# A change to a kernel

A Trainium2 kernel in Tile for eight cores. Each change is traced through the code before it is run; then its result is given, and at the end why.

## The reference

~~~python
import math
import jax, jax.numpy as jnp
from jax import lax
import numpy as np
D_MODEL = 1024
BATCH = 1
SEQ = 1024
DEPTH = 1
CHUNK = 64
D_MIX = D_MODEL
SB_HEADS = 8
SB_HEAD_DIM = 64
D_SB = SB_HEADS * SB_HEAD_DIM
CONV_GROUPS = 8
D_CONV = D_MIX - D_SB
CONV_WIDTH = 3
Q_BLOCK = 128
D_IN_PROJ = 3 * D_SB + 3 * D_CONV
PEER_HEADS = 8
N_KEYS = 128
N_EXPERTS = N_KEYS * N_KEYS
D_KEY = 256
D_HALF = D_KEY // 2
TOPK_HALF = 16
TOPK = 16
TOKEN_BLOCK = 128
EPS = 1e-6
kernel_name = "hymba_stickbreak_shortconv_peer_block"
def _rmsnorm(x, g):
    x32 = x.astype(jnp.float32)
    inv = lax.rsqrt(jnp.mean(x32 * x32, axis=-1, keepdims=True) + EPS)
    return (x32 * inv).astype(x.dtype) * g
def _stick_breaking(q, k, v):
    seq = q.shape[2]
    scale = 1.0 / math.sqrt(q.shape[-1])
    outs = []
    for i in range(seq // Q_BLOCK):
        q0 = i * Q_BLOCK
        kv_len = q0 + Q_BLOCK
        qb = q[:, :, q0:kv_len].astype(jnp.float32)
        kb = k[:, :, :kv_len].astype(jnp.float32)
        vb = v[:, :, :kv_len]
        z = jnp.einsum('bhqd,bhkd->bhqk', qb, kb) * scale
        t_pos = q0 + jnp.arange(Q_BLOCK)
        s_pos = jnp.arange(kv_len)
        mask = s_pos[None, :] < t_pos[:, None]
        log_beta = jax.nn.log_sigmoid(z)
        log_1m = jnp.where(mask, jax.nn.log_sigmoid(-z), 0.0)
        log_stick = lax.cumsum(log_1m, axis=3, reverse=True) - log_1m
        a = jnp.where(mask, jnp.exp(log_beta + log_stick), 0.0)
        outs.append(jnp.einsum('bhqk,bhkd->bhqd', a.astype(vb.dtype), vb))
    return jnp.concatenate(outs, axis=2)
def _short_conv(xc, b_gate, c_gate, conv_w):
    seq = xc.shape[1]
    u = c_gate * xc
    up = jnp.pad(u, ((0, 0), (CONV_WIDTH - 1, 0), (0, 0)))
    y = sum(conv_w[w] * up[:, w:w + seq] for w in range(CONV_WIDTH))
    return b_gate * y
def _peer(h, w_q, sub_keys, expert_u, expert_v):
    bsz, seq, d = h.shape
    tok = h.reshape(bsz * seq, d)
    q = (tok @ w_q).reshape(-1, PEER_HEADS, D_KEY)
    q1, q2 = q[..., :D_HALF], q[..., D_HALF:]
    s1 = jnp.einsum('thd,kd->thk', q1, sub_keys[0]).astype(jnp.float32)
    s2 = jnp.einsum('thd,kd->thk', q2, sub_keys[1]).astype(jnp.float32)
    v1, i1 = lax.top_k(s1, TOPK_HALF)
    v2, i2 = lax.top_k(s2, TOPK_HALF)
    cand_s = (v1[..., :, None] + v2[..., None, :]).reshape(-1, PEER_HEADS, TOPK_HALF * TOPK_HALF)
    cand_i = (i1[..., :, None] * N_KEYS + i2[..., None, :]).reshape(-1, PEER_HEADS, TOPK_HALF * TOPK_HALF)
    top_s, pos = lax.top_k(cand_s, TOPK)
    idx = jnp.take_along_axis(cand_i, pos, axis=-1)
    gate = jax.nn.softmax(top_s, axis=-1).astype(h.dtype)
    n_blk = tok.shape[0] // TOKEN_BLOCK
    xb = tok.reshape(n_blk, TOKEN_BLOCK, d)
    ib = idx.reshape(n_blk, TOKEN_BLOCK, PEER_HEADS, TOPK)
    gb = gate.reshape(n_blk, TOKEN_BLOCK, PEER_HEADS, TOPK)
    def block_fn(args):
        xt, it, gt = args
        u = expert_u[it]
        vv = expert_v[it]
        act = jax.nn.gelu(jnp.einsum('thkd,td->thk', u, xt), approximate=False)
        return jnp.einsum('thk,thkd->td', gt * act, vv)
    out = lax.map(block_fn, (xb, ib, gb))
    return out.reshape(bsz, seq, d)
def setup_float32(seed: int = 0) -> dict:
    key = jax.random.key(0)
    ks = jax.random.split(key, 16)
    f32 = jnp.float32
    def gain(k, n):
        return (1.0 + 0.02 * jax.random.normal(k, (DEPTH, n))).astype(f32)
    return {
        "x": jax.random.normal(ks[0], (BATCH, SEQ, D_MODEL), f32),
        "norm1_g": gain(ks[1], D_MODEL),
        "w_in": jax.random.normal(ks[2], (DEPTH, D_MODEL, D_IN_PROJ), f32) * D_MODEL ** -0.5,
        "q_norm_g": gain(ks[3], SB_HEAD_DIM),
        "k_norm_g": gain(ks[4], SB_HEAD_DIM),
        "conv_w": jax.random.normal(ks[5], (DEPTH, CONV_WIDTH, D_CONV), f32) * CONV_WIDTH ** -0.5,
        "sb_out_g": gain(ks[6], D_SB),
        "conv_out_g": gain(ks[7], D_CONV),
        "w_out": jax.random.normal(ks[8], (DEPTH, D_MIX, D_MODEL), f32) * D_MIX ** -0.5,
        "norm2_g": gain(ks[9], D_MODEL),
        "peer_w_q": jax.random.normal(ks[10], (DEPTH, D_MODEL, PEER_HEADS * D_KEY), f32) * D_MODEL ** -0.5,
        "peer_sub_keys": jax.random.normal(ks[11], (DEPTH, 2, N_KEYS, D_HALF), f32) * D_HALF ** -0.5,
        "peer_u": jax.random.normal(ks[12], (DEPTH, N_EXPERTS, D_MODEL), f32) * D_MODEL ** -0.5,
        "peer_v": jax.random.normal(ks[13], (DEPTH, N_EXPERTS, D_MODEL), f32) * 0.5,
    }
def reference_float32(x, norm1_g, w_in, q_norm_g, k_norm_g, conv_w, sb_out_g, conv_out_g,
              w_out, norm2_g, peer_w_q, peer_sub_keys, peer_u, peer_v):
    bsz, seq, _ = x.shape
    for l in range(DEPTH):
        h = _rmsnorm(x, norm1_g[l])
        proj = h @ w_in[l]
        q, k, v, xc, b_gate, c_gate = jnp.split(
            proj, [D_SB, 2 * D_SB, 3 * D_SB, 3 * D_SB + D_CONV, 3 * D_SB + 2 * D_CONV], axis=-1)
        q = _rmsnorm(q.reshape(bsz, seq, SB_HEADS, SB_HEAD_DIM), q_norm_g[l]).transpose(0, 2, 1, 3)
        k = _rmsnorm(k.reshape(bsz, seq, SB_HEADS, SB_HEAD_DIM), k_norm_g[l]).transpose(0, 2, 1, 3)
        v = v.reshape(bsz, seq, SB_HEADS, SB_HEAD_DIM).transpose(0, 2, 1, 3)
        sb = _stick_breaking(q, k, v).transpose(0, 2, 1, 3).reshape(bsz, seq, D_SB)
        cv = _short_conv(xc, b_gate, c_gate, conv_w[l])
        mixed = jnp.concatenate([_rmsnorm(sb, sb_out_g[l]), _rmsnorm(cv, conv_out_g[l])], axis=-1)
        x = x + mixed @ w_out[l]
        h2 = _rmsnorm(x, norm2_g[l])
        x = x + _peer(h2, peer_w_q[l], peer_sub_keys[l], peer_u[l], peer_v[l])
    return x
_drawn_inputs = setup_float32
def setup_float32(seed=0):
    import zlib
    import numpy as np
    out = dict(_drawn_inputs(seed))
    spreads = {}
    factors = {'q_norm_g': 11.161,
     'k_norm_g': 15.521,
     'conv_out_g': 2.81,
     'sb_out_g': 5.178,
     'norm2_g': 3.55}
    for name, (base, spread) in spreads.items():
        noise = np.random.default_rng([zlib.crc32(name.encode()), seed]).standard_normal(out[name].shape)
        drawn = base * np.exp(spread * noise) if base else spread * noise
        out[name] = __import__('jax').numpy.asarray(drawn.astype(out[name].dtype))
    for name, factor in factors.items():
        out[name] = (out[name] * factor).astype(out[name].dtype)
    return out
def setup_inputs():
    return {k: jnp.asarray(v).astype(jnp.bfloat16) for k, v in setup_float32(0).items()}
def reference(**inputs):
    out = reference_float32(**{k: v.astype(jnp.float32) for k, v in inputs.items()})
    return jax.tree.map(lambda v: v.astype(jnp.bfloat16), out)
~~~

## The kernel

This version passes the check below. Lines that stand in the diff are not repeated here, as marked.

~~~python
from concourse import mybir, bass
AF = mybir.ActivationFunctionType
OP = mybir.AluOpType
AX = mybir.AxisListType
BF = mybir.dt.bfloat16
F16 = mybir.dt.float16
F32 = mybir.dt.float32
I32 = mybir.dt.int32
GROUPS = [list(range(8))]
EPS = 1e-6
KB = 1024
NH = 2
TH = 512
TO = 64
BIG = 1.0e30
def input_shard_spec():
    cores = ("core_a", "core_b", "hbm")
    return {"peer_u": (None, cores, None), "peer_v": (None, cores, None)}
def kernel(tc, ins, outs):
    nc = tc.nc
    pid = nc.sync.partition_id()
    pida = nc.scalar.partition_id()
    x = ins["x"][0]
    out = outs[0][0]
    E = mybir.EngineType
    big_cm = tc.sbuf_pool(name="big", bufs=1)
    nrm_cm = tc.sbuf_pool(name="nrm", bufs=1)
    ps_cm = tc.psum_pool(name="ps", bufs=8)
    with big_cm as big, nrm_cm as nrm, ps_cm as psp:
        def bt(shape, dt, off, name):
            return big.tile(shape, dt, name=name, offset=off)
        turn = {}
        def rt(shape, dt, offs, name):
            turn[name] = turn.get(name, -1) + 1
            return bt(shape, dt, offs[turn[name] % len(offs)], name)
        def ps(shape=(128, 512), dt=F32, name="b", tag="b"):
            return psp.tile(list(shape), dt, name=name, tag=tag, bufs=3 if tag == "u" else 5)
        def bcast(dst, src, **kw):
            with tc.collective(replica_groups=GROUPS, shared_outs=[dst], sems=1) as cc:
                (r,) = cc.sems
# ... lines 41 to 83 stand in the diff
        nc.vector.memset(blk[:], 0.0)
        nc.vector.memset(blk[0:64, 0:64], 1.0)
        nc.vector.memset(blk[64:128, 64:128], 1.0)
        idb = nrm.tile([128, 128], BF, name="idb")
        nc.gpsimd.affine_select(out=idb[:], in_=ones[:], pattern=[[1, 128]], base=0,
                                channel_multiplier=-1, compare_op=OP.is_equal, fill=0.0)
        tri = nrm.tile([128, 128], BF, name="tri")
        nc.gpsimd.affine_select(out=tri[:], in_=ones[:], pattern=[[-1, 128]], base=0,
                                channel_multiplier=1, compare_op=OP.is_gt, fill=0.0)
        hid = nrm.tile([128, 128], BF, name="hid")
        nc.gpsimd.tensor_tensor(hid[:], tri[:], idb[:], op=OP.add)
        nc.gpsimd.tensor_scalar(hid[:], hid[:], BIG, None, op0=OP.mult)
        idf = nrm.tile([128, 128], F32, name="idf")
        nc.gpsimd.tensor_copy(idf[:], idb[:])
        iot = nrm.tile([128, 128], I32, name="iot")
        nc.gpsimd.iota(iot[:], pattern=[[1, 128]], base=0, channel_multiplier=0)
        iotc = nrm.tile([128, 50], I32, name="iotc")
        segs = []
        off = 0
        for a in range(8):
            nb = 16 // (a + 1)
            segs.append((a, off, nb))
            nc.gpsimd.iota(iotc[:, off:off + nb], pattern=[[1, nb]], base=a * 16, channel_multiplier=0)
            off += nb
        nc.gpsimd.iota(iotc[:, off:off + 8], pattern=[[16, 8]], base=8 * 16, channel_multiplier=0)
        tail_off = off
        iotm = nrm.tile([128, 128, 16], BF, name="iotm")
        nc.gpsimd.tensor_copy(iotm[:], iot[:].unsqueeze(2).to_broadcast([128, 128, 16]))
        sel = nrm.tile([128, 4, 128], BF, name="sel")
        nc.gpsimd.memset(sel[:], 0.0)
        def fill_sel():
            nc.vector.tensor_reduce(out=sel[:, 0, 0:16], in_=idb[:].rearrange("p (r i) -> p i r", i=16), axis=AX.X, op=OP.max)
            for m in range(1, 4):
                nc.vector.tensor_copy(sel[:, m, 32 * m:32 * m + 16], sel[:, 0, 0:16])
        epsc = nrm.tile([128, 1], F32, name="epsc")
        nc.vector.memset(epsc[:], EPS)
        pre = nrm.tile([128, 1], F32, name="pre")
        nc.scalar.activation(pre[:], epsc[:], AF.Sqrt)
        warm = ps(name="warm", tag="u")
        for _ in range(9):
            nc.tensor.matmul(warm[:], ones[:], ones[:, 0:1].to_broadcast([128, 512]), start=True, stop=True)
        g1p = ps([128, 8], BF, "g1p", "u")
        nc.tensor.transpose(g1p[:], g1t[:], idb[0:8, 0:8])
        g1c = nrm.tile([128, 8], F32, name="g1c")
# ... lines 128 to 134 stand in the diff
            with tc.high_priority():
                nc.vector.tensor_scalar(wg[d][:], wraw[:, d].rearrange("p g c -> p (g c)"), g1c[:, d:d + 1], None, op0=OP.mult)
            nc.vector.tensor_tensor(sq[d][:], xT[:, d, :], xT[:, d, :], op=OP.mult)
            if d % 2 == 1:
                nc.vector.tensor_tensor(sq[d][:], sq[d][:], sq[d - 1][:], op=OP.add)
        for n in range(2):
            for d in range(8):
                for g in range(3):
                    nc.tensor.matmul(pj[g][n][:], wg[d][:, g * 128:(g + 1) * 128], xT[:, d, N2[n]],
                                     start=(d == 0), stop=(d == 7))
            for j in range(4):
                for d in range(1, 8, 2):
                    c = n * 512 + j * 128
                    nc.tensor.matmul(pc[n][:, j, 0:1], sq[d][:, c:c + 128], ones[:, 0:1], start=(d == 1), stop=(d == 7))
        gp = ps([128, 28], BF, "gp")
        nc.tensor.transpose(gp[:], gt[:], idb[0:28, 0:28])
# ... lines 151 to 168 stand in the diff
            if n == 0:
# ... lines 170 to 274 stand in the diff
        h2T = [bt([128, 8, 8, TO], BF, (64 + 8 * h) * KB, f"h2T{h}") for h in range(NH)]
        x1n = [bt([128, 1024], F32, (176 + 4 * h) * KB, f"x1n{h}") for h in range(NH)]
# ... lines 277 to 283 stand in the diff
            msq = bt([128, 8, TO], BF, 138 * KB, "msq")
            nc.vector.tensor_tensor(msq[:], mr[:], mr[:], op=OP.mult)
            mp = ps(name="mp", tag=t)
            for r in range(8):
                nc.tensor.matmul(mp[:, :TO], blk[:], msq[:, r, :], start=(r == 0), stop=(r == 7))
            mg = bt([128, 8, TO], F16, 139 * KB, "mg")
            nc.vector.tensor_tensor(mg[:], mr[:], gob[:], op=OP.mult)
            im = nrm.tile([128, TO], F32, name="im")
            nc.scalar.activation(im[:], mp[:, :TO], AF.Sqrt, scale=1.0 / 512, bias=epsc[:])
            nc.vector.reciprocal(im[:], im[:])
            mn = bt([128, 8, TO], F16, 136 * KB, "mn")
            nc.vector.tensor_tensor(mn[:], mg[:], im[:].unsqueeze(1).to_broadcast([128, 8, TO]), op=OP.mult)
            xp = ps([128, 8, TO], F32, name="xp", tag=t)
# ... lines 297 to 302 stand in the diff
            nc.vector.tensor_tensor(xs[:], x1[:], x1[:], op=OP.mult)
            np_ = ps(name="np", tag=t)
            for d in range(8):
                nc.tensor.matmul(np_[:, :TO], ones[:], xs[:, d, :], start=(d == 0), stop=(d == 7))
            xg = bt([128, 8, TO], F32, 112 * KB, "xg")
            nc.vector.tensor_tensor(xg[:], x1[:], gc[:, 0:8].unsqueeze(2).to_broadcast([128, 8, TO]), op=OP.mult)
            iv2 = nrm.tile([128, TO], F32, name="iv2")
            nc.scalar.activation(iv2[:], np_[:, :TO], AF.Sqrt, scale=1.0 / 1024, bias=epsc[:])
            nc.vector.reciprocal(iv2[:], iv2[:])
            ho = bt([128, 8, TO], BF, 143 * KB, "ho")
            nc.vector.tensor_tensor(ho[:], xg[:], iv2[:].unsqueeze(1).to_broadcast([128, 8, TO]), op=OP.mult)
            nc.gpsimd.tensor_copy(x1p[h][:, :, :, 0:16], x1[:].rearrange("p d (m i) -> p d m i", m=4))
            bcast(h2T[h][:], ho[:], repeat="R p a t -> S p R a t")
        def x1_natural(h):
            for n in range(2):
                xt = ps([128, 4, 128], F32, name="xt")
                for d in range(4):
                    nc.tensor.transpose(xt[:, d, :], x1p[h][:, n * 4 + d].rearrange("p m i -> p (m i)"), idf[:])
                nc.scalar.copy(x1n[h][:, N2[n]], xt[:].rearrange("p a b -> p (a b)"))
        prs = [None] * NH
        def router(h):
            qT = bt([128, 2, 512], F16, 144 * KB, "qT")
            enc = bt([128, 4, 2, 128], I32, 146 * KB, "enc")
            cand = bt([128, 4, 50], F32, 150 * KB, "cand")
            ra = bt([128, 4, 16, 16], BF, 151 * KB, "ra")
            rb = bt([128, 4, 16, 16], F32, 153 * KB, "rb")
            tmp = bt([128, 2, 128], F32, 157 * KB, "tmp")
            for m in range(2):
                qp = ps(name="qp")
                for d in range(8):
                    nc.tensor.matmul(qp[:], wq[:, d, m * 128:(m + 1) * 128], h2T[h][:, :, d, :], start=(d == 0), stop=(d == 7))
                nc.scalar.copy(qT[:, m, :], qp[:])
            vv = nrm.tile([128, 4, 2, 16], F32, name="vv")
            for t in range(4):
                spx = ps([128, 2, 128], F32, "spx")
                for j in range(2):
                    nc.tensor.matmul(spx[:, j, :], qT[:, j, t * 128:(t + 1) * 128], kT[:, j, :], start=True, stop=True)
                nc.vector.scalar_tensor_tensor(enc[:, t], spx[:].bitcast(I32), -128,
                                               iot[:].unsqueeze(1).to_broadcast([128, 2, 128]),
                                               op0=OP.bitwise_and, op1=OP.bitwise_or)
                for j in range(2):
                    ev = enc[:, t, j, :].bitcast(F32)
                    nc.vector.max(vv[:, t, j, 0:8], ev)
                    nc.vector.match_replace(tmp[:, j, :], vv[:, t, j, 0:8], ev, -3.0e38)
                    nc.vector.max(vv[:, t, j, 8:16], tmp[:, j, :])
            ii = nrm.tile([128, 4, 2, 16], I32, name="ii")
            nc.vector.tensor_scalar(ii[:], vv[:].bitcast(I32), 127, None, op0=OP.bitwise_and)
            ib = nrm.tile([128, 4, 2, 16], BF, name="ib")
            nc.vector.tensor_copy(ib[:], ii[:])
            for a, o, nb in segs:
                nc.vector.tensor_tensor(cand[:, :, o:o + nb], vv[:, :, 0, a:a + 1].to_broadcast([128, 4, nb]),
                                        vv[:, :, 1, 0:nb], op=OP.add)
            nc.vector.tensor_tensor(cand[:, :, tail_off:tail_off + 8], vv[:, :, 0, 8:16],
                                    vv[:, :, 1, 0:1].to_broadcast([128, 4, 8]), op=OP.add)
            ci = cand[:].bitcast(I32)
            nc.vector.scalar_tensor_tensor(ci, ci, -256, iotc[:].unsqueeze(1).to_broadcast([128, 4, 50]),
                                           op0=OP.bitwise_and, op1=OP.bitwise_or)
            top = nrm.tile([128, 4, 16], F32, name="top")
            for t in range(4):
                nc.vector.max(top[:, t, 0:8], cand[:, t, :])
                nc.vector.match_replace(tmp[:, 0, 0:50], top[:, t, 0:8], cand[:, t, :], -3.0e38)
                nc.vector.max(top[:, t, 8:16], tmp[:, 0, 0:50])
            pk = nrm.tile([128, 3, 4, 16], F32, name="pk")
            pos = nrm.tile([128, 4, 16], I32, name="pos")
            posb = nrm.tile([128, 4, 16], BF, name="posb")
            for j in range(2):
                if j == 0:
                    nc.vector.tensor_scalar(pos[:], top[:].bitcast(I32), 240, 4, op0=OP.bitwise_and, op1=OP.logical_shift_right)
                else:
                    nc.vector.tensor_scalar(pos[:], top[:].bitcast(I32), 15, None, op0=OP.bitwise_and)
                nc.vector.tensor_copy(posb[:], pos[:])
                for t in range(4):
                    nc.vector.tensor_tensor(ra[:, t], posb[:, t].unsqueeze(1).to_broadcast([128, 16, 16]),
                                            iotm[:, 0:16, :], op=OP.is_equal)
                    nc.vector.tensor_tensor(rb[:, t], ra[:, t], ib[:, t, j, :].unsqueeze(2).to_broadcast([128, 16, 16]), op=OP.mult)
                    nc.vector.tensor_reduce(out=pk[:, j, t, :], in_=rb[:, t].rearrange("p a k -> p k a"), axis=AX.X, op=OP.add)
            ex = nrm.tile([128, 4, 16], F32, name="ex")
            sm = nrm.tile([128, 4], F32, name="sm")
            nc.vector.tensor_tensor(ex[:], top[:], top[:, :, 0:1].to_broadcast([128, 4, 16]), op=OP.subtract)
            nc.scalar.activation(ex[:], ex[:], AF.Exp)
            nc.vector.tensor_reduce(out=sm[:], in_=ex[:], axis=AX.X, op=OP.add)
            nc.vector.reciprocal(sm[:], sm[:])
            nc.vector.tensor_tensor(pk[:, 2], ex[:], sm[:].unsqueeze(2).to_broadcast([128, 4, 16]), op=OP.mult)
            pkb = nrm.tile([128, 3, 4, 16], BF, name="pkb")
            nc.vector.tensor_copy(pkb[:], pk[:])
            pr = bt([16, 8, 3, TO], BF, 146 * KB, "prsend")
            for j in range(3):
                pp = ps([16, 512], BF, "pp")
                for t in range(4):
                    nc.tensor.transpose(pp[:, t * 128:(t + 1) * 128], pkb[:, j, t, :], idb[:])
                nc.scalar.copy(pr[:, :, j, :], pp[:].rearrange("k (s t) -> k s t", s=8))
            pb = nrm.tile([128, 3, TO], BF, name="pb", bufs=2)
            bcast(pb[:], pr[:], rearrange="R k S j t -> S (R k) j t")
            return pb
        Gr = [bt([128, 8, 16, TO], BF, (128 + 16 * h) * KB, f"Gr{h}") for h in range(NH)]
        def gates(h, pb):
            Gs = bt([128, 8, 16, TO], BF, 112 * KB, "Gs")
            gv = Gs[:].rearrange("p c i t -> p t (c i)")
            for c in range(TO // 16):
                ts = slice(c * 16, c * 16 + 16)
                A = bt([128, 128, 16], BF, (160 + 8 * (c % 2)) * KB, "ohA")
                B = bt([128, 128, 16], BF, (164 + 8 * (c % 2)) * KB, "ohB")
                nc.vector.tensor_tensor(A[:], iotm[:], pb[:, 0, ts].unsqueeze(1).to_broadcast([128, 128, 16]), op=OP.is_equal)
                nc.vector.tensor_tensor(B[:], iotm[:], pb[:, 1, ts].unsqueeze(1).to_broadcast([128, 128, 16]), op=OP.is_equal)
                nc.vector.tensor_tensor(B[:], B[:], pb[:, 2, ts].unsqueeze(1).to_broadcast([128, 128, 16]), op=OP.mult)
                for t4 in range(4):
                    g = ps([128, 4, 128], F32, "g")
                    for i in range(4):
                        t = t4 * 4 + i
                        nc.tensor.matmul(g[:, i, :], B[:, :, t], A[:, :, t], start=True, stop=True)
                    nc.scalar.copy(gv[:, c * 16 + t4 * 4:c * 16 + t4 * 4 + 4, :], g[:])
            bcast(Gr[h][:], Gs[:], rearrange="R p S i t -> S p R i t")
        W = [[bt([128, TH], BF, (80 + 16 * h + i) * KB, f"W{h}_{i}") for i in range(16)] for h in range(NH)]
        def up(h):
            for i in range(16):
                u = ps(name="u", tag="u")
                for d in range(8):
                    nc.tensor.matmul(u[:], UT[i // 8][:, d, (i % 8) * 128:(i % 8 + 1) * 128],
                                     h2T[h][:, :, d, :].rearrange("p r (m t) -> p m r t", t=16), start=(d == 0), stop=(d == 7))
                nc.scalar.activation(W[h][i][:], u[:], AF.Gelu)
        def weigh(h):
            for i in range(16):
                wv = W[h][i][:].rearrange("p (m r t) -> p m r t", m=4, r=8)
                nc.vector.tensor_tensor(wv, wv, Gr[h][:, :, i, :].rearrange("p r (m t) -> p m r t", t=16), op=OP.mult)
        def part_tile(h, m):
            return bt([128, 1024], BF, (64 + 2 * m) * KB, f"part{h}{m}")
        def down(h, m, V, part):
            for n in range(2):
                yp = ps(name=f"yp{n}", tag="u")
                for i in range(16):
                    nc.tensor.matmul(yp[:], W[h][i][:, m * 128:(m + 1) * 128], V[i // 4][:, i % 4, N2[n]],
                                     start=(i == 0), stop=(i == 15))
                if n == 0:
                    nc.scalar.copy(part[:, N2[n]], yp[:])
                else:
                    nc.vector.tensor_copy(part[:, N2[n]], yp[:])
        def total(h, m, rcv, fin):
            q = slice(32 * m, 32 * m + 16)
            for n in range(2):
                fp = ps(name="fp")
                nc.tensor.matmul(fp[:], sel[:, m, :], rcv[:, N2[n]], start=True, stop=True)
                nc.vector.tensor_tensor(fin[q, N2[n]], fp[q, :], x1n[h][q, N2[n]], op=OP.add)
# ... lines 445 to 463 stand in the diff
        for q in range(4):
            nc.sync.dma_start(out=V[q][:], in_=vsrc[:, q * 4:q * 4 + 4])
        fill_sel()
        pb0 = router(0)
        gates(0, pb0)
        up(0)
        pb1 = router(1)
        gates(1, pb1)
        up(1)
        weigh(0)
        weigh(1)
        part0 = bt([128, 4, 1024], BF, 64 * KB, "part0")
        rcv0 = bt([128, 4, 1024], BF, 72 * KB, "rcv0")
        for m in range(4):
            down(0, m, V, part0[:, m])
        bcast(rcv0[:], part0[:], rearrange="R (S i) m d -> S (R i) m d")
        fin0 = bt([128, 1024], BF, 16 * KB, "fin0")
        fall0 = bt([128, 8, 1024], BF, 0, "fall0")
        parts = [bt([128, 1024], BF, (18 + 2 * m) * KB, f"part1{m}") for m in range(4)]
        rcvs = [bt([128, 1024], BF, (112 + 2 * m) * KB, f"rcv1{m}") for m in range(4)]
        fins = [bt([128, 1024], BF, (120 + 2 * m) * KB, f"fin1{m}") for m in range(4)]
        fall1 = bt([128, 8, 1024], BF, 144 * KB, "fall1")
        def finish(m):
            q = slice(32 * m, 32 * m + 16)
            total(1, m, rcvs[m], fins[m])
            bcast(fall1[q], fins[m][q], repeat="R p d -> S p R d")
            store(1, m, fall1)
        for m in range(4):
            down(1, m, V, parts[m])
            bcast(rcvs[m][:], parts[m][:], rearrange="R (S i) d -> S (R i) d")
            if m == 0:
                for n in range(2):
                    fp = ps(name="fp")
                    for k in range(4):
                        nc.tensor.matmul(fp[:], sel[:, k, :], rcv0[:, k, N2[n]], start=(k == 0), stop=(k == 3))
                    nc.vector.tensor_tensor(fin0[:, N2[n]], fp[:], x1n[0][:, N2[n]], op=OP.add)
                bcast(fall0[:], fin0[:], repeat="R p d -> S p R d")
                for k in range(4):
                    store(0, k, fall0)
            else:
                finish(m - 1)
        finish(3)
~~~

## The check

Each version is built for the chip and then run in the instruction-level simulator with its race detector on. The run must end, and the outputs must be finite and agree with the reference within bounds. A version can fail by a data race, a semaphore race, a deadlock, NaN or inf, wrong values, a read of memory that it has not written, or a refusal by the build. The simulator fills memory that was never written with NaN and refuses most reads of bytes that still belong to an earlier tile. Tile gives a tile its slot at its first write; tiles of one tag take their slots in the order in which the code first writes them, while other ready work may be reordered; a deadlock over slots is found when the kernel is built.

## Change 1, to the kernel above

~~~diff
--- before.py
+++ after.py
@@ -41,43 +41,42 @@
                 inc = cc.remote_dma_broadcast_einops(dst, src, remote_sem=r, **kw)
                 cc.wait_inc(r, inc, acquire=[dst])
         g1t = nrm.tile([8, 128], BF, name="g1t")
-        nc.gpsimd.dma_start(out=g1t[:], in_=ins["norm1_g"][0].rearrange("(a p) -> a p", p=128))
+        nc.scalar.dma_start(out=g1t[:], in_=ins["norm1_g"][0].rearrange("(a p) -> a p", p=128))
         xT = bt([128, 8, 1024], BF, 112 * KB, "xT")
         wraw = bt([128, 8, 6, 64], BF, 144 * KB, "wraw")
         wi = ins["w_in"][0].rearrange("(a p) (g c) -> p a g c", p=128, g=6)
         for d in range(8):
             nc.scalar.dma_start(out=wraw[:, d], in_=wi[:, d, :, bass.ds(pida * 64, 64)])
             nc.sync.dma_start_transpose(out=xT[:, d, :], in_=x[:, d * 128:(d + 1) * 128])
-        wout = bt([128, 8, 1024], BF, 32 * KB, "wout")
         gt = nrm.tile([28, 128], BF, name="gt")
-        nc.gpsimd.memset(gt[:], 0.0)
-        pidg = nc.gpsimd.partition_id()
-        nc.gpsimd.dma_start(out=gt[16:17, 0:64], in_=ins["q_norm_g"][:, :])
-        nc.gpsimd.dma_start(out=gt[16:17, 64:128], in_=ins["k_norm_g"][:, :])
-        nc.gpsimd.dma_start(out=gt[17:20, 64:128], in_=ins["conv_w"][0][:, bass.ds(pidg * 64, 64)])
-        nc.gpsimd.dma_start(out=gt[0:8, :], in_=ins["norm2_g"][0].rearrange("(a p) -> a p", p=128))
-        nc.gpsimd.dma_start(out=gt[8:16, 0:64], in_=ins["sb_out_g"][0].rearrange("(a p) -> a p", p=64))
-        nc.gpsimd.dma_start(out=gt[8:16, 64:128], in_=ins["conv_out_g"][0].rearrange("(a p) -> a p", p=64))
+        nc.vector.memset(gt[:], 0.0)
+        nc.sync.dma_start(out=gt[16:17, 0:64], in_=ins["q_norm_g"][:, :])
+        nc.sync.dma_start(out=gt[17:18, 0:64], in_=ins["k_norm_g"][:, :])
+        nc.sync.dma_start(out=gt[17:20, 64:128], in_=ins["conv_w"][0][:, bass.ds(pid * 64, 64)])
         kT = nrm.tile([128, 2, 128], BF, name="keysT")
         for j in range(2):
             nc.sync.dma_start_transpose(out=kT[:, j, :], in_=ins["peer_sub_keys"][0, j])
         UT = [bt([128, 8, 1024], BF, 16 * KB * e, f"UT{e}") for e in range(2)]
-        def load_u(e):
-            for d in range(8):
-                nc.sync.dma_start_transpose(out=UT[e][:, d, :],
-                                            in_=ins["peer_u"][0][e * 1024:(e + 1) * 1024, d * 128:(d + 1) * 128])
-        load_u(0)
+        def load_u(e, d):
+            nc.sync.dma_start_transpose(out=UT[e][:, d, :],
+                                        in_=ins["peer_u"][0][e * 1024:(e + 1) * 1024, d * 128:(d + 1) * 128])
+        wout = bt([128, 8, 1024], BF, 32 * KB, "wout")
+        for r in range(8):
+            load_u(0, r)
+            if r == 0:
+                nc.sync.dma_start(out=gt[0:8, :], in_=ins["norm2_g"][0].rearrange("(a p) -> a p", p=128))
+                nc.sync.dma_start(out=gt[8:16, 0:64], in_=ins["sb_out_g"][0].rearrange("(a p) -> a p", p=64))
+                nc.sync.dma_start(out=gt[8:16, 64:128], in_=ins["conv_out_g"][0].rearrange("(a p) -> a p", p=64))
+            if r % 2 == 1:
+                for half in range(2):
+                    nc.sync.dma_start(out=wout[half * 64:half * 64 + 64, r - 1:r + 1],
+                                      in_=ins["w_out"][0][half * 512 + (r - 1) * 64:half * 512 + (r + 1) * 64, :].rearrange("(r p) d -> p r d", p=64))
         xoT = []
         for h in range(NH):
             t = bt([128, 8, TO], BF, (144 + h) * KB, f"xoT{h}")
             nc.sync.dma_start(out=t[:], in_=xT[:, :, bass.ds(pid * TO + h * TH, TO)])
             xoT.append(t)
-        for half in range(2):
-            for r in range(0, 8, 4):
-                nc.gpsimd.dma_start(out=wout[half * 64:half * 64 + 64, r:r + 4],
-                                    in_=ins["w_out"][0][half * 512 + r * 64:half * 512 + r * 64 + 256, :].rearrange("(r p) d -> p r d", p=64))
         wq = nrm.tile([128, 8, 256], BF, name="wq")
-        nc.sync.dma_start(out=wq[:], in_=ins["peer_w_q"][0].rearrange("(a p) c -> p a c", p=128)[:, :, bass.ds(pid * 256, 256)])
         ones = nrm.tile([128, 128], BF, name="ones")
         nc.vector.memset(ones[:], 1.0)
         blk = nrm.tile([128, 128], BF, name="blk")
@@ -128,7 +127,8 @@
         nc.vector.tensor_copy(g1c[:], g1p[:])
         N2 = [slice(0, 512), slice(512, 1024)]
         pj = [[ps(name=f"pj{g}{n}", tag="b" if n == 0 else "u") for n in range(2)] for g in range(3)]
-        pc = [ps([128, 4, 4], F32, name=f"pc{n}") for n in range(2)]
+        pcs = ps([128, 2, 4, 4], F32, name="pc")
+        pc = [pcs[:, 0], pcs[:, 1]]
         wg = [bt([128, 384], F16, (96 + d) * KB, f"wg{d}") for d in range(8)]
         sq = [bt([128, 1024], BF, (160 + 2 * d) * KB, f"sq{d}") for d in range(8)]
         for d in range(8):
@@ -151,18 +151,40 @@
         gc = nrm.tile([128, 28], F32, name="gc")
         nc.vector.tensor_copy(gc[:], gp[:])
         gqk = nrm.tile([128, 1], F32, name="gqk")
-        nc.vector.tensor_scalar(gqk[0:64], gc[0:64, 16:17], 1.0, None, op0=OP.mult)
-        nc.vector.tensor_scalar(gqk[64:128], gc[64:128, 16:17], -8.0, None, op0=OP.mult)
-        qT, kN, vs, inv, mixed, rks = [], [], [], [], [], []
+        nc.vector.scalar_tensor_tensor(gqk[0:64], gc[0:64, 16:17], 8.0, gc[0:64, 17:18], op0=OP.mult, op1=OP.mult)
         H = slice(64, 128)
         L = slice(0, 64)
-        def prepare(n):
+        f = []
+        for n in range(2):
             o4 = 48 * KB + 8 * KB * n
-            sqk = bt([128, 512], BF, (182 + n) * KB, f"sqk{n}")
-            nc.scalar.activation(sqk[:], pj[0][n][:], AF.Square)
+            f.append(dict(
+                sqk=bt([128, 512], BF, (182 + n) * KB, f"sqk{n}"),
+                rr=nrm.tile([128, 3, 4], F32, name=f"rr{n}"),
+                rk=nrm.tile([128, 4], F32, name=f"rk{n}"),
+                wide=bt([128, 4, 2, 64], F32, o4, f"wide{n}"),
+                qf=bt([64, 512], F32, o4 + 2 * KB, f"qf{n}"),
+                iv=bt([64, 512], F32, o4 + 4 * KB, f"iv{n}"),
+                iv2=bt([64, 512], F32, o4 + 6 * KB, f"ivq{n}"),
+                q=bt([64, 512], F16, (176 + n) * KB, f"qT{n}"),
+                k=bt([64, 512], F16, (178 + n) * KB, f"kN{n}"),
+                vx=bt([128, 512], BF, (180 + n) * KB, f"vx{n}"),
+                bc=bt([128, 512], BF, (150 + n) * KB, f"bc{n}"),
+                v=bt([128, 4, 64], BF, 116 * KB + 512 * n, f"vs{n}"),
+                u0=bt([128, 512], F32, 160 * KB + 8 * KB * n, f"u0{n}"),
+                u=bt([128, 514], F32, 162 * KB + 8 * KB * n, f"uu{n}"),
+                y=bt([128, 512], F32, 164 * KB + 8 * KB * n + 512, f"y{n}"),
+                mixed=bt([128, TH], BF, (114 + n) * KB, f"mixed{n}")))
+        mixed = [f[n]["mixed"] for n in range(2)]
+        def squares(n):
+            t = f[n]
+            nc.scalar.activation(t["sqk"][:], pj[0][n][:], AF.Square)
             for j in range(4):
-                nc.tensor.matmul(pc[n][:, j, 1:3], sqk[:, j * 128:(j + 1) * 128], blk[:, 0:128:64], start=True, stop=True)
-            rr = nrm.tile([128, 3, 4], F32, name=f"rr{n}")
+                nc.tensor.matmul(pc[n][:, j, 1:3], t["sqk"][:, j * 128:(j + 1) * 128], blk[:, 0:128:64], start=True, stop=True)
+            nc.scalar.copy(t["vx"][:], pj[1][n][:])
+            nc.vector.tensor_copy(t["k"][:], pj[0][n][H])
+        def norms(n):
+            t = f[n]
+            rr = t["rr"]
             nc.vector.tensor_scalar(rr[:, 0], pc[n][:, :, 0], 1.0 / 1024, EPS, op0=OP.mult, op1=OP.add)
             for i in (1, 2):
                 nc.vector.scalar_tensor_tensor(rr[:, i], rr[:, 0], 64 * EPS, pc[n][:, :, i], op0=OP.mult, op1=OP.add)
@@ -170,105 +192,96 @@
                 nc.scalar.activation(rr[:], rr[:], AF.Sqrt)
                 nc.vector.reciprocal(rr[:], rr[:])
             else:
-                t = nrm.tile([128, 3, 4], F32, name="nt")
+                m = nrm.tile([128, 3, 4], F32, name="nt")
                 a = nrm.tile([128, 3, 4], F32, name="na")
-                nc.vector.tensor_copy(t[:], rr[:])
-                nc.vector.tensor_scalar(a[:].bitcast(I32), t[:].bitcast(I32), 1, None, op0=OP.logical_shift_right)
+                nc.vector.tensor_copy(m[:], rr[:])
+                nc.vector.tensor_scalar(a[:].bitcast(I32), m[:].bitcast(I32), 1, None, op0=OP.logical_shift_right)
                 nc.vector.tensor_scalar(rr[:].bitcast(I32), a[:].bitcast(I32), -1.0, float(0x5F375A86), op0=OP.mult, op1=OP.add)
                 for _ in range(3):
                     nc.vector.tensor_tensor(a[:], rr[:], rr[:], op=OP.mult)
-                    nc.vector.scalar_tensor_tensor(a[:], a[:], -0.5, t[:], op0=OP.mult, op1=OP.mult)
+                    nc.vector.scalar_tensor_tensor(a[:], a[:], -0.5, m[:], op0=OP.mult, op1=OP.mult)
                     nc.vector.scalar_tensor_tensor(rr[:], a[:], 1.5, rr[:], op0=OP.add, op1=OP.mult)
-            rk = nrm.tile([128, 2, 4], F32, name=f"rk{n}")
-            nc.vector.tensor_copy(rk[:, 0], rr[:, 2])
-            nc.vector.tensor_scalar(rk[:, 1], rr[:, 2], -1.0, None, op0=OP.mult)
-            wide = bt([128, 4, 2, 64], F32, o4, f"wide{n}")
+            wide = t["wide"]
             nc.vector.tensor_copy(wide[:], rr[:, 0:2].rearrange("p i j -> p j i").unsqueeze(3).to_broadcast([128, 4, 2, 64]))
+            nc.vector.tensor_scalar(t["rk"][:], rr[:, 2], -1.0, None, op0=OP.mult)
             row = ps(name="row")
             for j in range(4):
                 nc.tensor.matmul(row[:, j * 128:(j + 1) * 128], wide[:, j].rearrange("p i c -> p (i c)"), idf[:], start=True, stop=True)
-            qf = bt([64, 512], F32, o4 + 2 * KB, f"qf{n}")
-            nc.scalar.activation(qf[:], pj[0][n][L], AF.Identity, scale=gqk[L])
-            k = bt([64, 512], F16, (178 + n) * KB, f"kN{n}")
-            nc.vector.tensor_scalar(k[:], pj[0][n][H], gqk[H], None, op0=OP.mult)
-            q = bt([64, 512], F16, (176 + n) * KB, f"qT{n}")
-            nc.vector.tensor_tensor(q[:], qf[:], row[H], op=OP.mult)
-            vT = bt([64, 512], BF, (180 + n) * KB, f"vT{n}")
-            nc.scalar.copy(vT[:], pj[1][n][L])
+            nc.scalar.activation(t["qf"][:], pj[0][n][L], AF.Identity, scale=gqk[L])
+            nc.vector.tensor_tensor(t["q"][:], t["qf"][:], row[H], op=OP.mult)
+            nc.scalar.copy(t["bc"][:], pj[2][n][:])
             vp = ps([128, 4, 64], BF, "vp")
             for j in range(4):
-                nc.tensor.transpose(vp[:, j, :], vT[:, j * 128:(j + 1) * 128], idb[0:64, 0:64])
-            v = bt([128, 4, 64], BF, 116 * KB + 512 * n, f"vs{n}")
-            nc.vector.tensor_tensor(v[:], vp[:], rr[:, 0].unsqueeze(2).to_broadcast([128, 4, 64]), op=OP.mult)
-            iv = bt([64, 512], F32, o4 + 4 * KB, f"iv{n}")
-            nc.scalar.copy(iv[:], row[L])
-            qT.append(q)
-            kN.append(k)
-            vs.append(v)
-            inv.append(iv)
-            rks.append(rk)
-            mixed.append(bt([128, TH], BF, (114 + n) * KB, f"mixed{n}"))
-        uu = [bt([128, 514], F32, 160 * KB + 2112 * n, f"uu{n}") for n in range(2)]
-        def conv(n):
-            o4 = 164 * KB + 512 + 4 * KB * n
-            xcs = bt([128, 512], F32, o4, f"xcs{n}")
-            bs = bt([128, 512], F32, o4 + 2 * KB, f"bs{n}")
-            u = uu[n]
-            iv = inv[n]
-            nc.vector.tensor_tensor(xcs[H], pj[1][n][H], iv[:], op=OP.mult)
-            nc.vector.tensor_tensor(xcs[H], pj[2][n][H], xcs[H], op=OP.mult)
-            nc.vector.tensor_tensor(u[H, 2:514], xcs[H], iv[:], op=OP.mult)
-            nc.vector.tensor_tensor(bs[H], pj[2][n][L], iv[:], op=OP.mult)
+                nc.tensor.transpose(vp[:, j, :], t["vx"][L, j * 128:(j + 1) * 128], idb[0:64, 0:64])
+            nc.scalar.copy(t["iv"][:], row[L])
+            nc.scalar.activation(t["iv2"][:], row[L], AF.Square)
+            nc.vector.tensor_tensor(t["v"][:], vp[:], rr[:, 0].unsqueeze(2).to_broadcast([128, 4, 64]), op=OP.mult)
+        def conv_a(n):
+            t = f[n]
+            u = t["u"]
+            nc.vector.tensor_tensor(t["u0"][H], t["vx"][H], t["bc"][H], op=OP.mult)
+            nc.vector.tensor_tensor(u[H, 2:514], t["u0"][H], t["iv2"][:], op=OP.mult)
             if n == 0:
                 nc.gpsimd.memset(u[H, 0:2], 0.0)
             else:
-                nc.gpsimd.tensor_copy(u[H, 0:2], uu[0][H, 512:514])
-            y = xcs
-            nc.scalar.activation(y[H], u[H, 2:514], AF.Identity, scale=gc[H, 19:20])
+                nc.gpsimd.tensor_copy(u[H, 0:2], f[0]["u"][H, 512:514])
+            nc.scalar.activation(t["y"][H], u[H, 2:514], AF.Identity, scale=gc[H, 19:20])
+            nc.vector.tensor_tensor(t["u0"][H], t["bc"][L], t["iv"][:], op=OP.mult)
+        def conv_b(n):
+            t = f[n]
+            u, y = t["u"], t["y"]
             nc.vector.scalar_tensor_tensor(y[H], u[H, 1:513], gc[H, 18:19], y[H], op0=OP.mult, op1=OP.add)
             nc.vector.scalar_tensor_tensor(y[H], u[H, 0:512], gc[H, 17:18], y[H], op0=OP.mult, op1=OP.add)
-            nc.vector.tensor_tensor(mixed[n][H, :], y[H], bs[H], op=OP.mult)
+            nc.vector.tensor_tensor(t["mixed"][H, :], y[H], t["u0"][H], op=OP.mult)
         l2 = [bt([128, 512], F32, (96 + 2 * j) * KB, f"l2{j}") for j in range(8)]
-        def attention(q):
+        def attention(q, between=None):
             nj = 4 * q + 4
             S = None
-            Cs = {}
             cols = {}
-            for j in range(nj - 1, -1, -1):
-                c0 = max(0, 128 * j - 512 * q)
-                N = 512 - c0
-                cols[j] = (c0, N)
-                diag = j >= 4 * q
-                kj = kN[j // 4][:, (j % 4) * 128:(j % 4) * 128 + 128]
-                z = ps(name="z")
-                nc.tensor.matmul(z[:, :N], kj, qT[q][:, c0:512], start=True, stop=not diag)
-                if diag:
-                    nc.tensor.matmul(z[:, 0:128], idb[:], hid[:], start=False, stop=True)
-                sp = rt([128, 512], F16, [128 * KB, 129 * KB, 118 * KB], "sp")
-                nc.scalar.activation(sp[:, c0:512], z[:, :N], AF.Softplus, scale=rks[j // 4][:, 1, j % 4:j % 4 + 1])
-                C = ps(name="C")
-                nc.scalar.activation(l2[j][:, :N], z[:, :N], AF.Softplus, scale=rks[j // 4][:, 0, j % 4:j % 4 + 1])
-                nc.tensor.matmul(C[:, :N], tri[:], sp[:, c0:512], start=True, stop=(S is None))
-                if S is not None:
-                    nc.tensor.matmul(C[:, c0p - c0:N], ones[:], S[:, c0p:512], start=False, stop=True)
-                nc.vector.tensor_tensor(l2[j][:, :N], l2[j][:, :N], C[:, :N], op=OP.add)
-                Cs[j] = l2[j][:, :N]
-                if j > 0:
-                    S2 = rt([128, 512], BF, [131 * KB, 132 * KB, 133 * KB], "S")
-                    if S is None:
-                        nc.vector.tensor_copy(S2[:, c0:512], sp[:, c0:512])
-                    else:
-                        if c0p > c0:
-                            nc.vector.tensor_copy(S2[:, c0:c0p], sp[:, c0:c0p])
-                        nc.vector.tensor_tensor(S2[:, c0p:512], sp[:, c0p:512], S[:, c0p:512], op=OP.add)
-                    S = S2
-                    c0p = c0
+            for g in range(nj - 4, -1, -4):
+                zs = {}
+                for j in range(g + 3, g - 1, -1):
+                    c0 = max(0, 128 * j - 512 * q)
+                    N = 512 - c0
+                    cols[j] = (c0, N)
+                    diag = j >= 4 * q
+                    z = ps(name="z")
+                    nc.tensor.matmul(z[:, :N], f[j // 4]["k"][:, (j % 4) * 128:(j % 4) * 128 + 128], f[q]["q"][:, c0:512],
+                                     start=True, stop=not diag)
+                    if diag:
+                        nc.tensor.matmul(z[:, 0:128], idb[:], hid[:], start=False, stop=True)
+                    zs[j] = z
+                for j in range(g + 3, g - 1, -1):
+                    c0, N = cols[j]
+                    z = zs[j]
+                    sp = rt([128, 512], F16, [128 * KB, 129 * KB, 118 * KB, 119 * KB], "sp")
+                    nc.scalar.activation(sp[:, c0:512], z[:, :N], AF.Softplus, scale=f[j // 4]["rr"][:, 2, j % 4:j % 4 + 1])
+                    nc.scalar.activation(l2[j][:, :N], z[:, :N], AF.Softplus, scale=f[j // 4]["rk"][:, j % 4:j % 4 + 1])
+                    C = ps(name="C")
+                    nc.tensor.matmul(C[:, :N], tri[:], sp[:, c0:512], start=True, stop=(S is None))
+                    if S is not None:
+                        nc.tensor.matmul(C[:, c0p - c0:N], ones[:], S[:, c0p:512], start=False, stop=True)
+                    if j > 0:
+                        S2 = rt([128, 512], BF, [131 * KB, 132 * KB, 133 * KB], "S")
+                        if S is None:
+                            nc.vector.tensor_copy(S2[:, c0:512], sp[:, c0:512])
+                        else:
+                            if c0p > c0:
+                                nc.vector.tensor_copy(S2[:, c0:c0p], sp[:, c0:c0p])
+                            nc.vector.tensor_tensor(S2[:, c0p:512], sp[:, c0p:512], S[:, c0p:512], op=OP.add)
+                        S = S2
+                        c0p = c0
+                    nc.vector.tensor_tensor(l2[j][:, :N], l2[j][:, :N], C[:, :N], op=OP.add)
+                    if between and j == 2:
+                        between()
             o = ps(name="o")
             for j in range(nj):
                 c0, N = cols[j]
                 a = rt([128, 512], BF, [134 * KB, 135 * KB, 130 * KB], "a")
-                nc.scalar.activation(a[:, c0:512], Cs[j], AF.Exp, scale=-1.0)
-                nc.tensor.matmul(o[0:64, c0:512], vs[j // 4][:, j % 4, :], a[:, c0:512], start=(j == 0), stop=(j == nj - 1))
+                nc.scalar.activation(a[:, c0:512], l2[j][:, :N], AF.Exp, scale=-1.0)
+                nc.tensor.matmul(o[0:64, c0:512], f[j // 4]["v"][:, j % 4, :], a[:, c0:512], start=(j == 0), stop=(j == nj - 1))
+            return o
+        def attend(q, o):
             nc.vector.tensor_copy(mixed[q][0:64, :], o[0:64, :])
         gob = nrm.tile([128, 8, TO], BF, name="gob")
         nc.gpsimd.tensor_copy(gob[:], gc[:, 8:16].unsqueeze(2).to_broadcast([128, 8, TO]))
@@ -277,7 +290,7 @@
         x1q = bt([128, 8, 4, 32], F32, 184 * KB, "x1p")
         nc.gpsimd.memset(x1q[:], 0.0)
         x1p = [x1q, x1q]
-        def post(h):
+        def post(h, while_out=None):
             t = "u" if h == 0 else "b"
             mr = bt([128, 8, TO], BF, 137 * KB, "mr")
             bcast(mr[:], mixed[h][:].rearrange("p (s t) -> p s t", s=8), rearrange="R p S t -> S p R t")
@@ -297,6 +310,8 @@
             for d in range(8):
                 for r in range(8):
                     nc.tensor.matmul(xp[:, d, :], wout[:, r, d * 128:(d + 1) * 128], mn[:, r, :], start=(r == 0), stop=(r == 7))
+            if while_out:
+                while_out()
             x1 = bt([128, 8, TO], F32, 140 * KB, "x1")
             nc.vector.tensor_tensor(x1[:], xp[:], xoT[h][:], op=OP.add)
             xs = bt([128, 8, TO], BF, 142 * KB, "xs")
@@ -445,19 +460,25 @@
         def store(h, m, fall):
             q = slice(32 * m, 32 * m + 16)
             nc.sync.dma_start(out=out[h * TH:(h + 1) * TH, :].rearrange("(r k p) d -> p k r d", p=16, k=4)[:, m], in_=fall[q])
-        with tc.manual_schedule(engines={E.Activation}):
-            prepare(0)
-            attention(0)
-        conv(0)
-        prepare(1)
-        conv(1)
-        with tc.manual_schedule(engines={E.Activation}):
-            post(0)
+        def second():
+            norms(1)
+            conv_a(1)
+            conv_b(1)
+        with tc.manual_schedule(engines={E.Activation, E.DVE}):
+            squares(0)
+            norms(0)
+            o0 = attention(0, lambda: conv_a(0))
+            conv_b(0)
+            attend(0, o0)
+            squares(1)
+            post(0, second)
+        nc.sync.dma_start(out=wq[:], in_=ins["peer_w_q"][0].rearrange("(a p) c -> p a c", p=128)[:, :, bass.ds(pid * 256, 256)])
+        for d in range(8):
+            load_u(1, d)
+        o1 = attention(1)
+        attend(1, o1)
         x1_natural(0)
-        load_u(1)
-        with tc.manual_schedule(engines={E.Activation}):
-            attention(1)
-            post(1)
+        post(1)
         x1_natural(1)
         V = [bt([128, 4, 1024], BF, (32 + 8 * q) * KB, f"V{q}") for q in range(4)]
         vsrc = ins["peer_v"][0].rearrange("(g p) d -> p g d", p=128)
~~~

### Trace

1. The diff, hunk by hunk.
 - Loads: `g1t` moves to the scalar queue. The `gt` memset moves to DVE and its loads to sync, with `k_norm_g` now at `gt[17:18, 0:64]`. `load_u(e, d)` is interleaved with `wout`, and the `wq` load moves later.
 - PSUM: `pc0` and `pc1` become one tile `pcs`, tag b.
 - `gqk` becomes one product on partitions 0:64. The dict `f` gathers tiles at explicit offsets. `prepare` is split into `squares` and `norms`, and `conv` into `conv_a` and `conv_b`.
 - `k` is copied without a gain, `rk` shrinks to the negated factor, and `sp` and `l2` swap the sources of their scales.
 - `attention` issues four `z` at a time, takes `between` and returns `o`. `sp` rotates over four offsets.
 - `post` takes `while_out`. The driver puts Activation and DVE in manual order.

2. Gains. Does moving `k_norm_g` break the transposed columns? `gp` is the transpose of `gt`, so `gc[0:64,16]` is the q gain, `gc[0:64,17]` the k gain and `gc[64:128,17:20]` the conv taps. The two writes into row 17 cover columns 0:64 and 64:128. `gt[0:8,:]` and rows 8:16 are loaded as before. The new source `gc[0:64, 17:18]` therefore has a writer, and no overlap is found.

3. `pcs` in one bank: [128,2,4,4] fp32 is 128 bytes per partition. Per the Trainium skill's PSUM page, a `first_mm` matmul clears the written bits of the whole bank and leaves the data. For n=0, j=0 the group runs d=1,3,5,7 and closes before j=1 opens; n=1 does the same. The `pc[n][:, j, 1:3]` matmuls are single, start and stop together. No group is open while another starts, so sums already finished keep their data.

4. Slots of tag b (five): `pj00`, `pj10`, `pj20`, `pcs`, `gp`. `gp` frees after the `gc` copy, and `row` can take it. The copy to `vx` frees `pj10`, `qf` ends `pj00`, and the copy to `bc` ends `pj20`, all before `vp` is needed. `pcs` lives until `norms(1)`. Does `attention(0)` starve? Four `z` take the four free slots, so `C` for j=3 needs a release. `z[3]` has two readers, `sp` and `l2`, both issued on Activation before `C`, and neither waits on `C`. The slot comes free and the next trips repeat this.

5. Slots of tag u (three): `pj01`, `pj11`, `pj21`. `squares(1)` ends `pj11`; `pj01` and `pj21` stay until `norms(1)`, which is called inside `post(0)`. `mp` takes the one free slot and is read into `im`. `xp` then takes it, `second()` runs, and `row` and `vp` come from tag b. `np` needs a u slot only after `second()` has freed two. DVE order is `mn`, then `second`, then `x1`; nothing in `second` needs `x1`. No slot cycle appears.

6. Offsets. `wraw` takes 8*6*64*2 = 6144 bytes from 144 KB and ends at 150 KB, so `bc` at 150 and 151 KB is clear. `u` at 162 KB is 2056 bytes and `y` starts at 164.5 KB; n=1 begins at 168 KB. `wide`, `qf`, `iv`, `iv2` fill 48 to 56 KB and 56 to 64 KB. `sp` at 119 KB lies in the old `xT`, whose readers Tile orders first. No overlap among live tiles is seen.

7. Sign of the logits, old. The k gain was multiplied by -8.0, so the unmasked `z` was minus the logit, up to the positive factor rr2. `sp` used `rks[...][:, 1]`, which was -rr2, giving softplus(logit). `l2` used +rr2, giving softplus(-logit). On the diagonal block `idb` times `hid` adds `hid` to `z`. `hid` is `tri` plus `idb` times `BIG`: `tri` keeps p > f, so entries with key >= query get +1.0e30. There `sp` was softplus(-1e30*rr2) = 0 and `l2` was huge, so `a` was exp(-huge) = 0. The mask worked with the sign of that `z`.

8. Sign of the logits, new. `gqk` is `gc[0:64,16]*8.0*gc[0:64,17]`, positive 8, and `k` is a plain copy. Unmasked `z` is now plus the logit over rr2. `sp` uses `f[...]["rr"][:, 2]` = +rr2 and gives softplus(logit); `l2` uses `rk` = -rr2 and gives softplus(-logit). Unmasked entries keep their meaning. Does the mask follow the flip?

9. The lines `nc.gpsimd.tensor_scalar(hid[:], hid[:], BIG, None, op0=OP.mult)` and `BIG = 1.0e30` stand outside every hunk, and the matmul `z[:, 0:128], idb[:], hid[:]` still adds. So masked `z` is still about +1e30.

10. First trip, q=0, j=3: c0=384, N=128, `diag` true. For key p >= query f, `z` = 1e30 plus a small term. rr2 is near 1/sqrt(sum of 64 squares), about 1/8. `sp` is softplus(about 1.2e29), about 1.2e29, written to an `F16` tile whose largest finite value is 65504. It becomes inf on 128*129/2 = 8256 entries. `l2` there is softplus(-1.2e29) = 0, so the masked weight is not suppressed either.

11. Next read: `nc.tensor.matmul(C[:, :N], tri[:], sp[:, c0:512], ...)`. `tri` holds exact zeros, and 0 times inf is NaN, which spreads through `C`. `l2` adds `C`, `a` is exp of it, `o` sums over it and `mixed` takes `o`. `S2` also copies inf into bf16. If the fp16 conversion clipped at 65504 instead, `C` would be finite and huge, and the result wrong; the Trainium skill does not say how this conversion treats overflow.

12. Remaining places, briefly. `u0[H]` times `iv2[:]` starts at partitions 64 and 0, a mixed-quadrant pair that Tile guards with ordering. The `wq` load goes into its own tile before `router` reads it. `V` and `UT[1]` reuse older offsets whose readers Tile tracks.

13. Weighing. No slot cycle or unwritten read was found. The mask is certain on every schedule: the sign of `z` was turned but +1e30 in `hid` was not, so the first diagonal block of `attention(0)` yields inf in `sp` and NaN in `C`. The forecast is a failure by NaN or inf, with finite wrong values only if fp16 clips.

Verdict before the run: it produces NaN or inf (chance of passing: 3 in 100).

### Result

The version produced NaN or inf.

~~~text
concourse.bass_interp.WorkerFailure: Worker process crashed during simulation: 1 (exit code 1), 2 (exit code 1), 3 (exit code 1), 4 (exit code 1), 5 (exit code 1), 6 (exit code 1), 7 (exit code 1), 8 (exit code 1)
Worker 1 raised bass_rust.NonfiniteError: sp_466 has 8256 nonfinite elements, 50.390625%
(The other workers' errors are in this exception's `raised`, and on stderr.)
~~~

## Trying a fix

Steps 9 to 11 found it: `hid` still adds +1.0e30 after `z` changed sign. The 8256 nonfinite elements of `sp_466` are step 10's 128*129/2, 50.390625% of 128 by 128. Negating the single `hid` scaling restores zero `sp` and huge `l2` at masked entries.

~~~diff
--- before.py
+++ after.py
@@ -92,5 +92,5 @@
         hid = nrm.tile([128, 128], BF, name="hid")
         nc.gpsimd.tensor_tensor(hid[:], tri[:], idb[:], op=OP.add)
-        nc.gpsimd.tensor_scalar(hid[:], hid[:], BIG, None, op0=OP.mult)
+        nc.gpsimd.tensor_scalar(hid[:], hid[:], -BIG, None, op0=OP.mult)
         idf = nrm.tile([128, 128], F32, name="idf")
         nc.gpsimd.tensor_copy(idf[:], idb[:])
~~~

Masked `z` becomes about -1e30, so `sp` is 0 in F16, `l2` is about 1.2e29 in F32 and `a` is 0. `C` stays finite and unmasked logits keep their meaning. The patch adds no tile or instruction. What remains is a fault the NaN hid: the manual DVE order through `second`, or the rounding of `vx` and `bc` to BF. The recount of slots and offsets shows none, so a pass is likely. Chance of passing: 85 in 100.

The patched version passed the check.

The run confirms the sign of the mask: the patched version passed, though it was not run on a chip. The patch cures the fault. It adds no order and gives up neither an overlap nor a part of the change. `hid` is built once and both `attention` calls use it, so no other place needs mending. The worry about rounding and about the manual order in the forecast did not come true in this check.

## Why change 1 failed

The deciding rule comes from the code: the additive mask must have the sign that sends a masked entry to 0 through the scale of `sp` and to a huge value through the scale of `l2`. Before the change, the negated k gain and the scales `-rr2` and `+rr2` matched the positive mask.

On a chip this is harm too, by the code's arithmetic (not run): masked `l2` is softplus of a huge negative number, 0. If the fp16 write clips, the last key of a query's own block, which is always masked, gets `l2` and `C` of 0 and so weight 1, while the huge sums in `C` drive every earlier key to 0. If the write overflows, inf enters `C`. The outputs are wrong either way.

The trace in hindsight. The forecast was right. Steps 7 to 10 decided it: the sign before, the sign after, the untouched mask lines and the count of masked entries. Two side remarks are false, and the forecast rests on neither. Step 10 says that the masked weight is not suppressed because `l2` is 0, but `C` is added too, and it is huge or not finite for every key of the block except perhaps the last. Step 12 says that `UT[1]` reuses older offsets, but no earlier tile lies at its 16 to 32 KB; of the two, only `V` reuses older bytes. The 1/8 in step 10 is an estimate, and nothing rests on its exact value. Step 11's doubt about clipping is settled for the simulator, which reported `sp` as nonfinite. What a chip's conversion does stays open. Steps 3 to 6 and 12 found no second fault, and the patched version, with those lines unchanged, passed the check.

To carry over. When a change moves a sign from an operand to an activation's scale, follow every other term added into the same accumulator, here the additive mask, through both scales and into the output dtype's range.
